# Weight-split buffers merged into the shared SBUF pool, deeper split lookahead in the expert phase, and the expert hidden-layer evacuation moved into the next block's value product

A Trainium2 kernel in Tile, reviewed for correctness before it was run.

## The reference

~~~python
import jax, jax.numpy as jnp
from jax import lax
import numpy as np
D_MODEL = 1024
BATCH = 1
SEQ = 256
DEPTH = 2
CHUNK = 64
MEM_LEN = 256
HEAD_GROUP = 64
A_WIDTH = 384
B_WIDTH = 320
C_WIDTH = 320
MIX_WIDTH = A_WIDTH + B_WIDTH + C_WIDTH
N_MIX_GROUPS = MIX_WIDTH // HEAD_GROUP
C_GROUPS = C_WIDTH // HEAD_GROUP
A_KERNEL = 31
B_KERNEL = 3
GMLP_BLOCK = 128
PROJ_WIDTH = 2 * A_WIDTH + 3 * B_WIDTH + 2 * C_WIDTH
X_HEADS = 4
X_HEAD_DIM = D_MODEL // X_HEADS
D_FF = 2816
N_EXPERTS = 8
TOP_K = 2
D_EXPERT = 3584
N_DENSE = (DEPTH + 1) // 2
N_MOE = DEPTH // 2
EPS = 1e-6
kernel_name = "hybrid_conv_gmlp_moe_encoder"
def rmsnorm(x, g):
    xf = x.astype(jnp.float32)
    y = xf * lax.rsqrt(jnp.mean(xf * xf, axis=-1, keepdims=True) + EPS)
    return (y * g.astype(jnp.float32)).astype(x.dtype)
def layernorm(x, g, b):
    xf = x.astype(jnp.float32)
    mu = jnp.mean(xf, axis=-1, keepdims=True)
    xc = xf - mu
    var = jnp.mean(xc * xc, axis=-1, keepdims=True)
    y = xc * lax.rsqrt(var + EPS) * g.astype(jnp.float32) + b.astype(jnp.float32)
    return y.astype(x.dtype)
def causal_depthwise_conv(x, w):
    k, c = w.shape
    return lax.conv_general_dilated(
        x, w[:, None, :], window_strides=(1,), padding=[(k - 1, 0)],
        dimension_numbers=("NWC", "WIO", "NWC"), feature_group_count=c)
def chunk_spatial_gate(u, v, ws, bias):
    bsz, s, c = v.shape
    n_blocks = s // GMLP_BLOCK
    chunk_id = jnp.arange(GMLP_BLOCK) // CHUNK
    mask = chunk_id[:, None] >= chunk_id[None, :]
    ws = jnp.where(mask[None], ws, jnp.zeros((), ws.dtype))
    vb = v.reshape(bsz, n_blocks, GMLP_BLOCK, C_GROUPS, HEAD_GROUP)
    mixed = jnp.einsum("gij,bnjgc->bnigc", ws, vb) + bias.T[None, None, :, :, None]
    return u * mixed.reshape(bsz, s, c)
def hybrid_mixer(xn, w_in, conv_a_w, conv_a_b, ln_a_g, ln_a_b, conv_b_w,
                 ln_c_g, ln_c_b, gmlp_ws, gmlp_b, mix_out_g, w_mix_out):
    z = xn @ w_in
    splits = [A_WIDTH, 2 * A_WIDTH, 2 * A_WIDTH + B_WIDTH,
              2 * A_WIDTH + 2 * B_WIDTH, 2 * A_WIDTH + 3 * B_WIDTH]
    a_val, a_gate, b_gate, c_gate, b_in, c_z = jnp.split(z, splits, axis=-1)
    ya = a_val * jax.nn.sigmoid(a_gate)
    ya = causal_depthwise_conv(ya, conv_a_w) + conv_a_b
    ya = jax.nn.silu(layernorm(ya, ln_a_g, ln_a_b))
    yb = b_gate * causal_depthwise_conv(c_gate * b_in, conv_b_w)
    c_z = jax.nn.gelu(c_z)
    c_u, c_v = jnp.split(c_z, 2, axis=-1)
    c_v = layernorm(c_v, ln_c_g, ln_c_b)
    yc = chunk_spatial_gate(c_u, c_v, gmlp_ws, gmlp_b)
    y = jnp.concatenate([ya, yb, yc], axis=-1)
    bsz, s, _ = y.shape
    y = rmsnorm(y.reshape(bsz, s, N_MIX_GROUPS, HEAD_GROUP),
                mix_out_g.reshape(N_MIX_GROUPS, HEAD_GROUP)).reshape(bsz, s, MIX_WIDTH)
    return y @ w_mix_out
def memory_cross_attention(xn, memn, w_xq, w_xkv, w_xo):
    bsz, s, _ = xn.shape
    m = memn.shape[1]
    q = (xn @ w_xq).reshape(bsz, s, X_HEADS, X_HEAD_DIM)
    k, v = jnp.split(memn @ w_xkv, 2, axis=-1)
    k = k.reshape(bsz, m, X_HEADS, X_HEAD_DIM)
    v = v.reshape(bsz, m, X_HEADS, X_HEAD_DIM)
    scores = jnp.einsum("bshd,bmhd->bhsm", q, k).astype(jnp.float32) * (X_HEAD_DIM ** -0.5)
    p = jax.nn.softmax(scores, axis=-1).astype(v.dtype)
    o = jnp.einsum("bhsm,bmhd->bshd", p, v).reshape(bsz, s, D_MODEL)
    return o @ w_xo
def swiglu(x, w_gate, w_up, w_down):
    return (jax.nn.silu(x @ w_gate) * (x @ w_up)) @ w_down
def moe_swiglu(xn, w_router, w_gate, w_up, w_down):
    bsz, s, d = xn.shape
    xt = xn.reshape(-1, d)
    logits = (xt @ w_router).astype(jnp.float32)
    top_vals, top_idx = lax.top_k(logits, TOP_K)
    top_w = jax.nn.softmax(top_vals, axis=-1)
    combine = jnp.sum(jax.nn.one_hot(top_idx, N_EXPERTS, dtype=jnp.float32) * top_w[..., None], axis=1)
    combine = combine.astype(xn.dtype)
    y = jnp.zeros_like(xt)
    for e in range(N_EXPERTS):
        y = y + combine[:, e:e + 1] * swiglu(xt, w_gate[e], w_up[e], w_down[e])
    return y.reshape(bsz, s, d)
def setup_inputs(seed: int = 0) -> dict:
    key = jax.random.key(seed)
    ks = jax.random.split(key, 32)
    f32 = jnp.float32
    def nrm(k, shape, scale):
        return jax.random.normal(k, shape, f32) * scale
    def gain(k, shape):
        return 1.0 + 0.02 * jax.random.normal(k, shape, f32)
    return {
        "x": nrm(ks[0], (BATCH, SEQ, D_MODEL), 1.0),
        "mem": nrm(ks[1], (BATCH, MEM_LEN, D_MODEL), 1.0),
        "norm_mix_g": gain(ks[2], (DEPTH, D_MODEL)),
        "w_in": nrm(ks[3], (DEPTH, D_MODEL, PROJ_WIDTH), D_MODEL ** -0.5),
        "conv_a_w": nrm(ks[4], (DEPTH, A_KERNEL, A_WIDTH), A_KERNEL ** -0.5),
        "conv_a_b": nrm(ks[5], (DEPTH, A_WIDTH), 0.02),
        "ln_a_g": gain(ks[6], (DEPTH, A_WIDTH)),
        "ln_a_b": nrm(ks[7], (DEPTH, A_WIDTH), 0.02),
        "conv_b_w": nrm(ks[8], (DEPTH, B_KERNEL, B_WIDTH), B_KERNEL ** -0.5),
        "ln_c_g": gain(ks[9], (DEPTH, C_WIDTH)),
        "ln_c_b": nrm(ks[10], (DEPTH, C_WIDTH), 0.02),
        "gmlp_ws": nrm(ks[11], (DEPTH, C_GROUPS, GMLP_BLOCK, GMLP_BLOCK), GMLP_BLOCK ** -0.5),
        "gmlp_b": 1.0 + nrm(ks[12], (DEPTH, C_GROUPS, GMLP_BLOCK), 0.1),
        "mix_out_g": gain(ks[13], (DEPTH, MIX_WIDTH)),
        "w_mix_out": nrm(ks[14], (DEPTH, MIX_WIDTH, D_MODEL), MIX_WIDTH ** -0.5),
        "norm_x_g": gain(ks[15], (DEPTH, D_MODEL)),
        "norm_mem_g": gain(ks[16], (DEPTH, D_MODEL)),
        "w_xq": nrm(ks[17], (DEPTH, D_MODEL, D_MODEL), D_MODEL ** -0.5),
        "w_xkv": nrm(ks[18], (DEPTH, D_MODEL, 2 * D_MODEL), D_MODEL ** -0.5),
        "w_xo": nrm(ks[19], (DEPTH, D_MODEL, D_MODEL), D_MODEL ** -0.5),
        "norm_ffn_g": gain(ks[20], (DEPTH, D_MODEL)),
        "ffn_w_gate": nrm(ks[21], (N_DENSE, D_MODEL, D_FF), D_MODEL ** -0.5),
        "ffn_w_up": nrm(ks[22], (N_DENSE, D_MODEL, D_FF), D_MODEL ** -0.5),
        "ffn_w_down": nrm(ks[23], (N_DENSE, D_FF, D_MODEL), D_FF ** -0.5),
        "moe_router": nrm(ks[24], (N_MOE, D_MODEL, N_EXPERTS), D_MODEL ** -0.5),
        "moe_w_gate": nrm(ks[25], (N_MOE, N_EXPERTS, D_MODEL, D_EXPERT), D_MODEL ** -0.5),
        "moe_w_up": nrm(ks[26], (N_MOE, N_EXPERTS, D_MODEL, D_EXPERT), D_MODEL ** -0.5),
        "moe_w_down": nrm(ks[27], (N_MOE, N_EXPERTS, D_EXPERT, D_MODEL), D_EXPERT ** -0.5),
        "norm_final_g": gain(ks[28], (D_MODEL,)),
    }
def reference(x, mem, norm_mix_g, w_in, conv_a_w, conv_a_b, ln_a_g, ln_a_b, conv_b_w,
              ln_c_g, ln_c_b, gmlp_ws, gmlp_b, mix_out_g, w_mix_out, norm_x_g, norm_mem_g,
              w_xq, w_xkv, w_xo, norm_ffn_g, ffn_w_gate, ffn_w_up, ffn_w_down,
              moe_router, moe_w_gate, moe_w_up, moe_w_down, norm_final_g):
    h = x
    for layer in range(DEPTH):
        h = h + hybrid_mixer(rmsnorm(h, norm_mix_g[layer]), w_in[layer], conv_a_w[layer],
                             conv_a_b[layer], ln_a_g[layer], ln_a_b[layer], conv_b_w[layer],
                             ln_c_g[layer], ln_c_b[layer], gmlp_ws[layer], gmlp_b[layer],
                             mix_out_g[layer], w_mix_out[layer])
        h = h + memory_cross_attention(rmsnorm(h, norm_x_g[layer]), rmsnorm(mem, norm_mem_g[layer]),
                                       w_xq[layer], w_xkv[layer], w_xo[layer])
        hn = rmsnorm(h, norm_ffn_g[layer])
        i = layer // 2
        if layer % 2 == 0:
            h = h + swiglu(hn, ffn_w_gate[i], ffn_w_up[i], ffn_w_down[i])
        else:
            h = h + moe_swiglu(hn, moe_router[i], moe_w_gate[i], moe_w_up[i], moe_w_down[i])
    return rmsnorm(h, norm_final_g)
_drawn_inputs = setup_inputs
def setup_inputs(seed=0):
    import zlib
    import numpy as np
    out = dict(_drawn_inputs(seed))
    spreads = {}
    factors = {'ln_c_g': 3.771,
     'ln_c_b': 3.247,
     'norm_x_g': 8.0,
     'norm_mem_g': 3.846,
     'norm_final_g': 7.483,
     'norm_ffn_g': 3.169}
    for name, (base, spread) in spreads.items():
        noise = np.random.default_rng([zlib.crc32(name.encode()), seed]).standard_normal(out[name].shape)
        drawn = base * np.exp(spread * noise) if base else spread * noise
        out[name] = __import__('jax').numpy.asarray(drawn.astype(out[name].dtype))
    for name, factor in factors.items():
        out[name] = (out[name] * factor).astype(out[name].dtype)
    return out
~~~

## The kernel before

This version passed the check below.

Parts that the change does not touch are left out, as marked.

~~~python
import contextlib
import numpy as np
import concourse.bass as bass
from concourse import mybir
F32 = mybir.dt.float32
F32R = mybir.dt.float32r
BF16 = mybir.dt.bfloat16
I32 = mybir.dt.int32
AF = mybir.ActivationFunctionType
OP = mybir.AluOpType
AX = mybir.AxisListType
SP_ = mybir.EngineType.SP
P = 128
D = 1024
S = 256
NT = S // P
KC = D // P
AW, BW, CW = 384, 320, 320
AK, BK = 31, 3
HEADS = 4
FF = 2816
NE = 8
FE = 3584
EPS = 1e-6
RSQRT_SEED = 1597463007.0
C_MIX, C_X, C_MEM, C_FFN, C_OUT = 0, 8, 16, 24, 32
C_AW, C_AB, C_BW, C_GB = 40, 133, 136, 145
NCC = 150
KORD = [6, 7, 4, 5, 3, 0, 1, 2]
ORDER = ["L 13 s b k a 4 k 5 k m 8 g 11 r k k 41 k 68 k 30 x t k 183 v1000 v8 33",
         "7 b s a k k k 4 m g 23 k k r k 42 k 86 v 31 t 14 v4 66"]
TAPS = [(3, 4, 1), (3, 4, 2)]
SCALE_A = [1, 1]
ATTEND = ["q0 q1 S0 q2 S1 T0 q3 O0 T1 S2 S3 O1.T2.T3.O2.O3.",
          "q0 q1 S0 q2 T0 S1 q3 T1 O0 S2 S3 O1..T2 T3.O2 O3.."]
FULL = ["1111111110001100", "0110001111101100"]
SPL = [(j * 512, min(512, FF - j * 512)) for j in range((FF + 511) // 512)]
KEPT = 2
R_BUFS = 16
M_BUFS = 8
SPLIT_BUFS = 3
SPLIT_AHEAD = 3
HALF = 64
SMALL = 4
LEAD = 3
NJ = FE // 512
SMALL_BUFS = 24
def trunk(tc, x, xt_in, mem, mt_in, wa, wb, wc, wl0, wk1, wl1, wff, wmoe, cc, tk, moec, ident_d, gfin, out):
    nc = tc.nc
    PE, ACT, DVE, POOL = nc.tensor, nc.scalar, nc.vector, nc.gpsimd
    with contextlib.ExitStack() as c:
        c.enter_context(tc.manual_schedule())
        cp = c.enter_context(tc.tile_pool(name="cp", bufs=1))
        rp = c.enter_context(tc.tile_pool(name="rp", bufs=R_BUFS))
        mp = c.enter_context(tc.tile_pool(name="mp", bufs=M_BUFS))
        hp = c.enter_context(tc.tile_pool(name="hp", bufs=SPLIT_BUFS))
        sp = c.enter_context(tc.tile_pool(name="sp", bufs=SMALL_BUFS))
        pp = c.enter_context(tc.tile_pool(name="pp", bufs=8, space=bass.MemoryType.PSUM))
        n_ = [0]
        def nm(s):
            n_[0] += 1
            return f"{s}{n_[0]}"
        def R(shape, dt=F32, s="r"):
            return rp.tile(shape, dt, name=nm(s), tag="r")
        def M(shape, dt=F32, s="m"):
            return mp.tile(shape, dt, name=nm(s), tag="m")
        def T(shape, dt=F32):
            return sp.tile(shape, dt, name=nm("t"), tag="t")
        def mm(s="mm"):
            return pp.tile([P, 512], F32, name=nm(s), tag="mm")
        h = [cp.tile([P, D], F32, name=f"h{t}") for t in range(NT)]
        ident = cp.tile([P, P], F32, name="ident")
        cct = cp.tile([P, 2 * NCC], F32, name="cct")
        warm = sp.tile([P, 1], F32, name="warm", tag="t")
# ... lines 75 to 90 left out
        def pop(n):
            while n and bg:
                q = bg.pop(0)
                q.pop(0)()
# ... lines 95 to 97 left out
        class Stream:
            def __init__(self, srcs, ahead):
                self.src = srcs
                self.parts = [(i, j, w, f) for i, (_, w, full) in enumerate(srcs) for j, f in enumerate(full)]
                self.ahead = ahead
                self.raw, self.split, self.nd, self.ns, self.i = {}, {}, 0, 0, 0
                self.tiles = {}
                self.wide = False
            def dma(self, upto, then=None):
                while self.nd < min(upto, len(self.src)):
                    a, w, full = self.src[self.nd]
                    n = len(full)
                    r = R([P, n * w], s="w")
                    if callable(a):
                        a = a()
                    if self.nd:
                        nc.sync.dma_start(out=r, in_=a)
                    else:
                        for j in range(n):
                            nc.sync.dma_start(out=r[:, j * w:(j + 1) * w], in_=a[:, j * w:(j + 1) * w])
                            if then and j == 0:
                                then()
                    self.raw[self.nd] = r
                    self.nd += 1
            def do_split(self):
                c, j, w, full = self.parts[self.ns]
                self.dma(c + 1)
                if full:
                    self.split[self.ns] = self.raw[c][:, j * w:(j + 1) * w]
                    self.ns += 1
                    self.dma(c + self.ahead)
                    return
                n = len(self.src[c][2])
                if c not in self.tiles:
                    self.tiles = {c: (hp.tile([P, n * w], F32R, name=nm("hi"), tag="hi"),
                                      hp.tile([P, n * w], F32R, name=nm("lo"), tag="lo"))}
                hi, lo = self.tiles[c]
                m = n - j if self.wide else 1
                ws = slice(j * w, (j + m) * w)
                r = self.raw[c][:, ws]
                ACT.activation(hi[:, ws], r, AF.Copy)
                DVE.tensor_tensor(lo[:, ws], r, hi[:, ws].bitcast(F32), op=OP.subtract)
                for i in range(j, j + m):
                    ws = slice(i * w, (i + 1) * w)
                    self.split[self.ns] = hi[:, ws], lo[:, ws]
                    self.ns += 1
                self.dma(c + self.ahead)
            def get(self, held=0):
                i = self.i
                c0 = self.parts[i - held][0]
                while (self.ns < min(i + 1 + SPLIT_AHEAD, len(self.parts))
                       and self.parts[self.ns][0] < c0 + SPLIT_BUFS):
                    self.do_split()
                self.i += 1
                return self.split.pop(i)
            def many(self, n):
                return [self.get(held=j) for j in range(n)]
        def mm3(ps, ah, al, bh, bl, start, stop):
            PE.matmul(ps, ah, bh, start=start, stop=False)
            PE.matmul(ps, ah, bl, start=False, stop=False)
            PE.matmul(ps, al, bh, start=False, stop=stop)
        def tok(t):
            return slice(t * P, (t + 1) * P)
        def rsqrt(v, n):
            y, vh = T([P, n]), T([P, n])
            DVE.tensor_scalar(y.bitcast(I32), v.bitcast(I32), -0.5, RSQRT_SEED, op0=OP.mult, op1=OP.add)
            DVE.tensor_scalar(vh, v, -0.5, None, op0=OP.mult)
            a = T([P, n])
            for _ in range(3):
                pop(1)
# ... lines 168 to 177 left out
        class Rms:
            def __init__(self, src):
                self.src = src
                self.nt = len(src)
                self.ss = T([P, self.nt, 2])
            def sq(self, t, n):
# ... lines 184 to 190 left out
            def all(self):
# ... lines 192 to 194 left out
                return self.r()
        def evict_hl(hi, lo, ps):
            ACT.activation(hi, ps, AF.Copy)
            DVE.tensor_tensor(lo, ps, hi.bitcast(F32), op=OP.subtract)
        def evict_bank(items):
            for hi, lo, ps, g in items:
                ACT.activation(hi, ps, AF.Copy, scale=g)
            for hi, lo, ps, g in items:
                DVE.scalar_tensor_tensor(lo, ps, g, hi.bitcast(F32), op0=OP.mult, op1=OP.subtract)
        class XT:
            def __init__(self, s="xt"):
                self.t = [R([P, 2, 4, S], F32R, s=s) for _ in range(2)]
            def hi(self, k, sl=slice(None)):
                return self.t[k // 4][:, 0, k % 4, sl]
            def lo(self, k, sl=slice(None)):
                return self.t[k // 4][:, 1, k % 4, sl]
        def transpose_in(xt, xs, l, gcol, ks):
            for k0 in range(0, len(ks), 2):
                kk = ks[k0:k0 + 2]
                ps = mm().rearrange("p (k s) -> p k s", k=2)
                for j, k in enumerate(kk):
                    for t in range(NT):
                        PE.transpose(ps[:, j, tok(t)], xs[:, t, k * P:(k + 1) * P], ident)
                evict_bank([(xt.hi(k), xt.lo(k), ps[:, j, :], col(l, gcol + k)) for j, k in enumerate(kk)])
        class Norm:
            def __init__(self, l, gcol, split=True, more=()):
# ... lines 221 to 224 left out
            def T(self, t, k0s=(0, 4)):
                for k0 in k0s:
# ... lines 227 to 231 left out
                    if self.split:
                        evict_bank([(self.xt.hi(k, tok(t)), self.xt.lo(k, tok(t)), p_, g) for k, p_, g in src])
                    else:
                        for k, p_, g in src:
                            if k0:
                                ev = lambda k=k, p_=p_, g=g: DVE.tensor_scalar(
                                    self.xf[:, k, tok(t)], p_, g, None, op0=OP.mult)
                                if t:
# ... lines 240 to 244 left out
            def load(self, raw, k0, k1):
                ks = range(k0, k1)
                gs = [col(self.l, self.g + k) for k in ks]
                for k, g in zip(ks, gs):
                    ACT.activation(self.xt.hi(k), raw[:, k, :], AF.Copy, scale=g)
                for k, g in zip(ks, gs):
                    DVE.scalar_tensor_tensor(self.xt.lo(k), raw[:, k, :], g, self.xt.hi(k).bitcast(F32),
                                             op0=OP.mult, op1=OP.subtract)
            def stats(self):
                self.rms.sq(1, 1)
                self.r = self.rms.r()
        def proj_cm(st, xt, ps):
            wh, wl = st.get()
            for k in range(KC):
                w = slice(k * P, (k + 1) * P)
                mm3(ps, wh[:, w], wl[:, w], xt.hi(k), xt.lo(k), k == 0, k == KC - 1)
        def residual(accs, t, n):
            w = slice(n * 512, (n + 1) * 512)
            DVE.tensor_tensor(h[t][:, w], accs[t][n], h[t][:, w], op=OP.add)
        def out_parts(parts, ks, accs, src, first, last, nxt):
            for t in range(NT):
                for n in range(2):
                    w = slice(n * 512, (n + 1) * 512)
                    for i, k in enumerate(ks):
                        a, b = src(k, t)
                        mm3(accs[t][n], a, b, parts[i][0][:, w], parts[i][1][:, w],
                            first and i == 0, last and i == len(ks) - 1)
                    if last:
                        residual(accs, t, n)
                        if t == 1 and n == 0:
                            nxt.T(0)
                        if (t, n) != (1, 1):
                            nxt.rms.sq(t, n)
        def banks():
            return [[mm("acc") for _ in range(2)] for _ in range(NT)]
        def project_out(st, order, src, nxt, hook):
            accs = banks()
            for i, k in enumerate(order[:-3]):
                hook(i)
                out_parts([st.get()], [k], accs, src, i == 0, False, None)
            hook(KC - 3)
            out_parts(st.many(3), order[-3:], accs, src, False, True, nxt)
        mct = cp.tile([P, 256], F32, name="mct")
        rb = mct[:, 0:S]
# ... lines 289 to 306 left out
        class KV:
# ... lines 308 to 317 left out
            def keep_split(self, c):
                hi, lo = R([P, 2, 1024], F32R, s="khi"), R([P, 2, 1024], F32R, s="klo")
                for j in range(2):
                    ACT.activation(hi[:, j], self.raw[:, j], AF.Copy)
                    DVE.tensor_tensor(lo[:, j], self.raw[:, j], hi[:, j].bitcast(F32), op=OP.subtract)
                    self.kept[2 + 2 * c + j] = hi[:, j], lo[:, j]
            def load(self):
                self.mt = R([P, KC, S], s="mt")
# ... lines 326 to 333 left out
            def k_block(self, st):
# ... lines 335 to 342 left out
                for k in range(KC):
                    ks = slice(k * P, (k + 1) * P)
                    if type(w) is tuple:
                        mm3(self.kps[:, d, :], w[0][:, ks], w[1][:, ks], self.ms.hi(k), self.ms.lo(k),
                            k == 0, k == KC - 1)
                    else:
# ... lines 349 to 352 left out
            def split_m(self, halves=(0, 1)):
                if halves[0] == 0:
                    self.ms = XT("ms")
                for i in halves:
# ... lines 357 to 359 left out
                    DVE.tensor_tensor(t[:, 1], src, t[:, 0].bitcast(F32), op=OP.subtract)
            def v_head(self, st, mid=None):
                hd = self.nv
                self.nv += 1
                if hd % 2 == 0:
                    self.v[hd // 2] = R([P, 2, 2, NT, S], F32R, s="v")
                ps = mm().rearrange("p (t s) -> p t s", t=2)
                parts = st.many(2)
                for t in range(NT):
                    for k in range(KC):
                        p_ = parts[k // 4]
                        w = slice((k % 4) * S, (k % 4 + 1) * S)
                        if type(p_) is tuple:
                            mm3(ps[:, t, :], self.ms.hi(k, tok(t)), self.ms.lo(k, tok(t)),
                                p_[0][:, w], p_[1][:, w], k == 0, k == KC - 1)
                        else:
                            PE.matmul(ps[:, t, :], self.mt[:, k, tok(t)], p_[:, w], start=k == 0, stop=k == KC - 1)
                    if t == 0 and mid:
                        mid()
                v = self.v[hd // 2]
                evict_hl(v[:, 0, hd % 2], v[:, 1, hd % 2], ps)
# ... lines 381 to 384 left out
        def token_group(st, xt, nb, width, per, taps, hooks):
            ps = [[mm("z") for _ in range(nb)] for _ in range(NT)]
            for i in range(KC // per):
                wh, wl = st.get()
                pop(taps)
                for t in range(NT):
                    for b in range(nb):
                        for j in range(per):
                            k = i * per + j
                            w = slice((j * nb + b) * width, (j * nb + b + 1) * width)
                            mm3(ps[t][b][:, 0:width], xt.hi(k, tok(t)), xt.lo(k, tok(t)),
                                wh[:, w], wl[:, w], k == 0, k == KC - 1)
                if i in hooks:
                    hooks[i]()
            return [[b[:, 0:width] for b in row] for row in ps]
        def mixer(l, st, kv, norm, start):
# ... lines 401 to 419 left out
            def tap(dst, src, k, n, wc, bc=None):
                w = col(l, wc + k)[0:n]
                if k:
                    return lambda: DVE.scalar_tensor_tensor(dst, src[:, k:k + S], w, dst, op0=OP.mult, op1=OP.add)
                if bc is None:
                    return lambda: ACT.activation(dst, src[:, 0:S], AF.Copy, scale=w)
                return lambda: ACT.activation(dst, src[:, 0:S], AF.Identity, scale=w, bias=col(l, bc)[0:n])
            def a_block(i, hooks):
                z = token_group(st, xt, 1, 2 * P, 4, TAPS[l][0], hooks)
# ... lines 429 to 475 left out
            def ln(dst, src, g, b, on_dve):
# ... lines 477 to 496 left out
                return stats, affine
            def group_rms(c0, n, on_act):
                ng = n // 64
                ss = T([P, NT * ng])
# ... lines 501 to 673 left out
        class Step:
            ahead = before = mid = nxt = half = done = None
        def up(st, s, accs, mid=None):
            np_ = s.w // 128
            per = 1024 // s.w
# ... lines 679 to 684 left out
            if mid:
                parts = st.many(np_)
                for t in range(NT):
                    for i in range(np_):
                        part(i, *parts[i], t)
                        if t == 0 and i == np_ // 2 - 1:
                            mid()
            else:
                for i in range(np_):
# ... lines 694 to 696 left out
        def act_T(s):
            s.ah, s.al = [], []
            both = R([P, NT, 2, 512], F32R, s="ah")
            for t in range(NT):
# ... lines 701 to 706 left out
                s.al.append(al)
        def down(st, s, hook=None):
            nf = s.w // P
            if s.first:
# ... lines 711 to 718 left out
            for f in range(nf):
                wh, wl = st.get()
                for t in range(NT):
                    for n in range(2):
                        w = slice(n * 512, (n + 1) * 512)
                        mm3(accs[t][n], *src(f, t), wh[:, w], wl[:, w], s.first and f == 0, False)
                if f == nf // 2 - 1 and hook:
                    hook()
        def swiglu(st, steps):
            prev = None
            for s in steps:
                if s.before:
                    s.before()
                g = [mm() for _ in range(NT)]
                up(st, s, g, s.mid)
                s.a = []
                for t in range(NT):
                    a = M([P, 512], s="a")
                    ACT.activation(a[:, 0:s.w], g[t][:, 0:s.w], AF.Silu, scale=s.r(t))
                    s.a.append(a)
                if prev:
                    act_T(prev)
                u = [mm() for _ in range(NT)]
                up(st, s, u)
                for t in range(NT):
                    a, b = s.a[t][:, 0:s.w], u[t][:, 0:s.w]
                    DVE.scalar_tensor_tensor(a, b, s.r(t), a, op0=OP.mult, op1=OP.mult)
                if prev:
                    down(st, prev, None if s is not steps[-1] else lambda: act_T(s))
                prev = s
            down(st, prev)
        def dense_ffn(st, norm, nxt, before):
            box = {}
            steps = []
            def first_mid():
                norm.T(1)
                table(AF.Silu)
                norm.stats()
            for i, (c0, w) in enumerate(SPL):
                s = Step()
                s.w, s.box = w, box
                s.x = lambda k, t: (norm.xt.hi(k, tok(t)), norm.xt.lo(k, tok(t)))
                s.r = lambda t: norm.r[:, t:t + 1]
                s.first, s.last = i == 0, i == len(SPL) - 1
                if i == 0:
                    s.mid = first_mid
                s.before = before.get(i)
                if s.last:
                    s.nxt = nxt
                steps.append(s)
            swiglu(st, steps)
        iota = mct[:, 128:256]
        twice = cp.tile([P, HALF], F32, name="twice")
        tri = cp.tile([P, 2, P], BF16, name="tri")
# ... lines 773 to 779 left out
        def route(norm):
# ... lines 781 to 817 left out
            slot = cp.tile([P, NT, NE], F32, name="slot")
            DVE.scalar_tensor_tensor(slot, pos, 1.0, sel, op0=OP.add, op1=OP.mult)
            comb = cp.tile([P, NT, NE], F32, name="comb")
            nmax = cp.tile([P, 1], I32, name="nmax")
            a, dm, ex, w1, w2 = T([P, NT, NE]), T([P, NT, 1]), T([P, NT]), T([P, NT]), T([P, NT])
            slotp = cp.tile([P, NT, NE], F32, name="slotp")
            combp = cp.tile([P, NT, NE], F32, name="combp")
            which = cp.tile([P, NE], I32, name="which")
            bases = cp.tile([P, NE], F32, name="bases")
            no = NE - 1
            sel7 = cp.tile([P, no, no], F32, name="sel7")
# ... lines 829 to 913 left out
        class Place:
            def __init__(self, run, i, small):
                self.run, self.i, self.small = run, i, small
                self.n = HALF if small else P
            def gather(self):
                i, n = self.i, self.n
# ... lines 920 to 942 left out
                def back():
# ... lines 944 to 947 left out
                    ACT.activation(self.scat, ps[:, 0:S], AF.Copy)
                return [one_hot] + [lambda k=k: block(k) for k in range(0, KC, 512 // n)] + [back]
            def prepare(self):
                first, *rest = self.gather()
# ... lines 952 to 964 left out
                DVE.scalar_tensor_tensor(h[t][:, w], ps, self.run.comb[:, t, self.i:self.i + 1], h[t][:, w],
                                         op0=OP.mult, op1=OP.add)
            def done(self):
                later.append(lambda: None)
                for n in range(2):
                    for t in range(NT):
                        later.append(lambda t=t, n=n: self.part(t, n))
        class Block:
            def __init__(self, st, place, j):
                self.st, self.place, self.first, self.last = st, place, j == 0, j == NJ - 1
                self.small = place.small
            def product(self, x, out, items, first, last):
                if self.small:
                    ops = [(x[:, f].rearrange("p i s -> p (i s)"), it[i]) for i in range(2) for f, *it in items]
                else:
                    ops = [(x[:, f, i], w) for f, wh, wl in items for i, w in ((0, wh), (0, wl), (1, wh))]
                for i, (a, w) in enumerate(ops):
                    PE.matmul(out, a, w, start=first and i == 0, stop=last and i == len(ops) - 1)
            def up(self, out):
                for c in range(2):
                    items = []
                    for i, (wh, wl) in enumerate(self.st.many(2)):
                        items += [(4 * c + 2 * i + q, wh[:, q * 512:(q + 1) * 512], wl[:, q * 512:(q + 1) * 512])
                                  for q in range(2)]
                    self.product(self.place.xg, out, items, c == 0, c == 1)
            def copy(self, ps):
                m = M([P, 512], s="gu")
                ACT.activation(m, ps, AF.Copy)
                return m
            def turn(self, m):
                n = self.place.n
                ps = mm()
                for f in range(4):
                    w = m[:, f * P:(f + 1) * P]
                    if self.small:
                        PE.matmul(ps[:, f * n:(f + 1) * n], w, twice, start=True, stop=True)
                    else:
                        PE.transpose(ps[:, f * n:(f + 1) * n], w, ident)
                return ps[:, 0:4 * n]
            def gate(self):
                g = mm()
                self.up(g)
                if self.small:
                    self.g = self.copy(g)
                else:
                    self.a = M([P, 512], s="a")
                    ACT.activation(self.a, g, AF.Silu)
            def value(self):
                u = mm()
                self.up(u)
                if self.small:
                    self.u = self.copy(u)
                else:
                    DVE.tensor_tensor(self.a, u, self.a, op=OP.mult)
            def gated(self):
                if self.small:
                    ps = self.turn(self.g)
                    self.a = M([P, 4 * HALF], s="a")
                    ACT.activation(self.a, ps, AF.Silu)
            def hidden(self):
                n = self.place.n
                if self.small:
                    ps = self.turn(self.u)
                    self.hl = M([P, 4, 2, n], F32R, s="hl")
                    DVE.tensor_tensor(self.a, ps, self.a, op=OP.mult)
                    v = self.a.rearrange("p (f s) -> p f s", f=4)
                else:
                    v = self.turn(self.a).rearrange("p (f s) -> p f s", f=4)
                    self.hl = R([P, 4, 2, n], F32R, s="hl")
                hi, lo = self.hl[:, :, 0], self.hl[:, :, 1]
                ACT.activation(hi, v, AF.Copy)
                DVE.tensor_tensor(lo, v, hi.bitcast(F32), op=OP.subtract)
            def down(self, hook=None, end=None):
                p = self.place
                if self.first:
                    p.acc = [mm("acc") for _ in range(2)]
                for c in range(2):
                    parts = self.st.many(2)
                    for n in range(2):
                        w = slice(n * 512, (n + 1) * 512)
                        items = [(2 * c + i, wh[:, w], wl[:, w]) for i, (wh, wl) in enumerate(parts)]
                        self.product(self.hl, p.acc[n], items, self.first and c == 0, self.last and c == 1)
                        if self.last and c == 1:
                            p.half(n, p.acc[n])
                    if c == 0 and hook:
                        hook()
                if self.last:
                    (end or p.done)()
        class Run:
# ... lines 1054 to 1058 left out
                self.saved.append(R([P, NT, D], s="hs"))
                for t in range(NT):
                    ACT.activation(self.saved[0][:, t, :], h[t], AF.Copy)
            def blocks(self, st, steps, before):
                fin = Final()
                prev = None
                todo = [Block(st, p, j) for p, j in steps]
                for i, b in enumerate(todo):
                    last = i == len(todo) - 1
                    if i in before:
                        before[i]()
                    if last:
                        fin.load()
                    b.gate()
                    pe_later()
                    if prev:
                        prev.hidden()
                    pe_later()
                    b.value()
                    pe_later()
                    b.gated()
                    if prev:
                        prev.down(b.hidden if last else None)
                    pe_later()
                    prev = b
                while later:
                    pe_later()
                table(AF.Sqrt)
                prev.down(end=lambda: fin.all(prev.place.part))
        def merged():
            large = [(p, j) for p in [0] + list(range(1 + SMALL, NE)) for j in range(NJ)]
            small = [(p, j) for p in range(1, 1 + SMALL) for j in range(NJ)]
            order = large[:LEAD]
            for i in range(max(len(large) - LEAD, len(small))):
                order += small[i:i + 1] + large[LEAD + i:LEAD + i + 1]
            return order
        def chunks(order, at):
            src = []
            for i, (p, j) in enumerate(order):
                src += [at(p, 6 * j + c) for c in range(4)]
                if i:
                    q, k = order[i - 1]
                    src += [at(q, 6 * k + c) for c in (4, 5)]
            q, k = order[-1]
            src += [at(q, 6 * k + c) for c in (4, 5)]
            return [(a, 1024, (False, False)) for a in src]
        where = {}
        def dynamic(p, i):
            if not p:
                return wmoe[0, i]
            def ap():
                if p not in where:
                    where[p] = nc.values_load(where["tile"][0:1, p:p + 1], engines=[SP_], min_val=1, max_val=NE - 1)
                return wmoe[bass.ds(where[p], 1), i].rearrange("o p w -> (o p) w")
            return ap
        def moe(st, routed, weights, sort, combine):
            slot, comb, slotp, combp, which, bases, nmax, r, saved = routed
            where["tile"] = which
            order = merged()
            run = Run(slotp, combp, r, saved)
            places = [Place(run, p, 1 <= p <= SMALL) for p in range(NE)]
            places[0].run = Run(slot, comb, r, saved)
            st.wide = True
            first = places[0].gather()
            later.append(first.pop())
            later.append(combine)
            for i, f in enumerate(first):
                f()
                if i == 0:
                    for _ in range(2):
                        st.do_split()
                    weights()
                    sort()
            st.ahead = R_BUFS - 7
            before = {}
            at = {x: i for i, x in enumerate(order)}
            def add(i, f):
                before.setdefault(i, []).append(f)
            add(LEAD, run.save)
            for p in range(1, NE):
                add(max(1, at[p, 0] - 3), places[p].prepare)
            run.blocks(st, [(places[p], j) for p, j in order],
                       {i: lambda fs=fs: [f() for f in fs] for i, fs in before.items()})
        def moe_rest(routed):
            slot, comb, slotp, combp, which, bases, nmax, r, saved = routed
            here = T([P, NT, NE])
            DVE.tensor_tensor(here, slot, bases.unsqueeze(1).to_broadcast([P, NT, NE]), op=OP.subtract)
            run = Run(here, comb, r, saved)
            places = [Place(run, p, False) for p in range(NE)]
            order = [(p, j) for p in range(NE) for j in range(NJ)]
            st = Stream(chunks(order, lambda p, i: wmoe[p, i]), R_BUFS - 7)
            st.wide = True
            for f in places[0].gather():
                f()
            run.blocks(st, [(places[p], j) for p, j in order],
                       {NJ * p - 1: places[p].prepare for p in range(1, NE)})
        def seq(a, n, w, full=None):
            full = full or (False,) * (n * a.shape[0])
            return [(a[i], w, full[i * n:(i + 1) * n]) for i in range(a.shape[0])]
        def group(l):
            return seq(wa[l], 2, 1024) + seq(wb[l], 2, 3 * BW) + seq(wc[l], 2, 2 * CW)
        def rest(l, a):
            f = tuple(x == "1" for x in FULL[l])
            n = l * KEPT
            f = f[2 * (l + n):14] + (False,) * 8 + f[14:16] + (False,) * 16
            return seq(a[n:], 2, 1024, f)
        one = (FULL[1][0] == "1",), (FULL[1][1] == "1",)
        st = Stream(group(0) + rest(0, wl0) + seq(wff, 2, 1024) + seq(wk1[0:1], 1, 1024, one[0]) + group(1)
                    + seq(wk1[1:2], 1, 1024, one[1]) + rest(1, wl1) + chunks(merged(), dynamic), 3)
        st.dma(2, load_first)
        load_rest()
# ... lines 1170 to 1183 left out
        attention(0, st, kv, norm, nxt)
        st.ahead = 4
        kv1 = KV(1)
        norm, nxt = nxt, Norm(1, C_MIX)
        steps = {0: [kv1.load], 1: [kv1.prep], 2: [kv1.split_m]}
        for c in range(KEPT):
            steps.setdefault(c + 1, []).append(lambda c=c: kv1.keep_load(c))
            steps.setdefault(c + 2, []).insert(0, lambda c=c: kv1.keep_split(c))
        dense_ffn(st, norm, nxt, {i: lambda fs=fs: [f() for f in fs] for i, fs in steps.items()})
        st.ahead = 3
        load_moe()
        norm = nxt
        def start1():
            kv1.k_block(st)
            table(AF.Sigmoid)
            norm.T(1)
            norm.stats()
        norm = mixer(1, st, kv1, norm, start1)
        nxt = Norm(1, C_FFN, split=False)
        attention(1, st, kv1, norm, nxt)
        st.ahead = R_BUFS - 2
        routed, *pieces = route(nxt)
        moe(st, routed, *pieces)
        nv = nc.values_load(routed[6][0:1, 0:1], min_val=0, max_val=S)
        with tc.If(nv > P):
            moe_rest(routed)
def _halves(blocks):
    a = np.stack(blocks)
    n = a.shape[0]
    return np.ascontiguousarray(a.reshape(n // 2, 2, P, 1024).transpose(0, 2, 1, 3).reshape(n // 2, P, 2048))
def _cm(w, cols):
    return w[:, cols].reshape(KC, P, P).transpose(1, 0, 2).reshape(P, 1024)
def _groups(a):
    w = a["w_in"]
    ga = np.stack([_halves([
        np.concatenate([w[l][:, o + i * P:o + (i + 1) * P] for o in (0, AW)], 1)
        .reshape(2, 4, P, 2 * P)[g].transpose(1, 0, 2).reshape(P, 1024)
        for i in range(3) for g in range(2)]) for l in range(2)])
    out = [ga]
    for c0, n in ((2 * AW, 3 * BW), (2 * AW + 3 * BW, 2 * CW)):
        v = w[:, :, c0:c0 + n]
        out.append(np.ascontiguousarray(
            v.reshape(2, KC // 2, 2, P, n).transpose(0, 1, 3, 2, 4).reshape(2, KC // 2, P, 2 * n)))
# ... lines 1227 to 1244 left out
def _ffn_blocks(wg, wu, wd, spl):
    def up(w, c0, n):
        per = 1024 // n
        b = w[:, c0:c0 + n].reshape(KC // per, per, P, n)
        return [b[i].transpose(1, 0, 2).reshape(P, 1024) for i in range(KC // per)]
    def dn(c0, n):
        return [wd[c0 + f * P:c0 + (f + 1) * P] for f in range(n // P)]
    return [(up(wg, c0, n), up(wu, c0, n), dn(c0, n)) for c0, n in spl]
def _pipeline(steps):
    blocks = []
    prev = None
    for g, u, d in steps:
        blocks += g + u
        if prev is not None:
            blocks += prev
        prev = d
    return blocks + prev
def _layout(a):
    a = {k: np.asarray(v) for k, v in a.items()}
# ... lines 1264 to 1273 left out
    for e in range(NE):
        steps = _ffn_blocks(a["moe_w_gate"][0, e], a["moe_w_up"][0, e], a["moe_w_down"][0, e],
                            [(j * 512, 512) for j in range(NJ)])
        moe.append(_halves([b for s in steps for p in s for b in p]))
    f["wmoe"] = np.stack(moe)
    cc = np.zeros((2, P, NCC), np.float32)
    tk = np.zeros((2, P, 2048), np.float32)
# ... lines 1281 to 1307 left out
_INS = ["x", "x_t", "mem", "mem_t", "wa", "wb", "wc", "wl0", "wk1", "wl1", "wff", "wmoe", "cc", "tk", "moec", "ident", "gfin"]
_OUTS = [((S, D), "float32")]
def kernel(**inputs):
    import concourse.bacc as _bacc
    import concourse.tile as _tile
    from concourse.bass_utils import run_bass_kernel_spmd as _run
    laid = _layout(inputs)
    nc = _bacc.Bacc("TRN2", target_bir_lowering=False, num_devices=1)
    arrays, args = {}, []
    for name in _INS:
        a = np.ascontiguousarray(laid[name])
        arrays[f"in_{name}_dram"] = a
        args.append(nc.dram_tensor(f"in_{name}_dram", a.shape, mybir.dt.from_np(a.dtype), kind="ExternalInput").ap())
    for i, (shape, dtype) in enumerate(_OUTS):
        dt = mybir.dt.from_np(np.dtype(dtype))
        args.append(nc.dram_tensor(f"out_{i}_dram", shape, dt, kind="ExternalOutput").ap())
# ... lines 1324 to 1328 left out
~~~

## The change

The separate pool for the hi/lo halves of split weights is removed and its six 8 KiB slots are given to the shared pool, so raw weights, split weights and activations draw on one set of 22 slots. In the expert phase the stream can then hold five split chunks instead of three and needs fewer raw chunks in flight. The hi/lo evacuation of the previous block's hidden activations moves into the middle of the current block's value product. TensorE then has matmuls to run while ScalarE and VectorE produce those halves.

~~~diff
--- before.py
+++ after.py
@@ -35,12 +35,13 @@
           "q0 q1 S0 q2 T0 S1 q3 T1 O0 S2 S3 O1..T2 T3.O2 O3.."]
 FULL = ["1111111110001100", "0110001111101100"]
 SPL = [(j * 512, min(512, FF - j * 512)) for j in range((FF + 511) // 512)]
 KEPT = 2
-R_BUFS = 16
+R_BUFS = 22
 M_BUFS = 8
-SPLIT_BUFS = 3
-SPLIT_AHEAD = 3
+SPLIT_BUFS, SPLIT_AHEAD = 3, 3
+WIDE_BUFS, WIDE_AHEAD = 5, 8
+WIDE_LOAD = 5
 HALF = 64
 SMALL = 4
 LEAD = 3
 NJ = FE // 512
@@ -52,9 +53,8 @@
         c.enter_context(tc.manual_schedule())
         cp = c.enter_context(tc.tile_pool(name="cp", bufs=1))
         rp = c.enter_context(tc.tile_pool(name="rp", bufs=R_BUFS))
         mp = c.enter_context(tc.tile_pool(name="mp", bufs=M_BUFS))
-        hp = c.enter_context(tc.tile_pool(name="hp", bufs=SPLIT_BUFS))
         sp = c.enter_context(tc.tile_pool(name="sp", bufs=SMALL_BUFS))
         pp = c.enter_context(tc.tile_pool(name="pp", bufs=8, space=bass.MemoryType.PSUM))
         n_ = [0]
         def nm(s):
@@ -128,10 +128,10 @@
                     self.dma(c + self.ahead)
                     return
                 n = len(self.src[c][2])
                 if c not in self.tiles:
-                    self.tiles = {c: (hp.tile([P, n * w], F32R, name=nm("hi"), tag="hi"),
-                                      hp.tile([P, n * w], F32R, name=nm("lo"), tag="lo"))}
+                    self.tiles = {c: (R([P, n * w], F32R, s="hi"),
+                                      R([P, n * w], F32R, s="lo"))}
                 hi, lo = self.tiles[c]
                 m = n - j if self.wide else 1
                 ws = slice(j * w, (j + m) * w)
                 r = self.raw[c][:, ws]
@@ -144,10 +144,10 @@
                 self.dma(c + self.ahead)
             def get(self, held=0):
                 i = self.i
                 c0 = self.parts[i - held][0]
-                while (self.ns < min(i + 1 + SPLIT_AHEAD, len(self.parts))
-                       and self.parts[self.ns][0] < c0 + SPLIT_BUFS):
+                ahead, bufs = (WIDE_AHEAD, WIDE_BUFS) if self.wide else (SPLIT_AHEAD, SPLIT_BUFS)
+                while self.ns < min(i + 1 + ahead, len(self.parts)) and self.parts[self.ns][0] < c0 + bufs:
                     self.do_split()
                 self.i += 1
                 return self.split.pop(i)
             def many(self, n):
@@ -979,10 +979,12 @@
                 else:
                     ops = [(x[:, f, i], w) for f, wh, wl in items for i, w in ((0, wh), (0, wl), (1, wh))]
                 for i, (a, w) in enumerate(ops):
                     PE.matmul(out, a, w, start=first and i == 0, stop=last and i == len(ops) - 1)
-            def up(self, out):
+            def up(self, out, mid=None):
                 for c in range(2):
+                    if c and mid:
+                        mid()
                     items = []
                     for i, (wh, wl) in enumerate(self.st.many(2)):
                         items += [(4 * c + 2 * i + q, wh[:, q * 512:(q + 1) * 512], wl[:, q * 512:(q + 1) * 512])
                                   for q in range(2)]
@@ -1008,11 +1010,11 @@
                     self.g = self.copy(g)
                 else:
                     self.a = M([P, 512], s="a")
                     ACT.activation(self.a, g, AF.Silu)
-            def value(self):
+            def value(self, mid=None):
                 u = mm()
-                self.up(u)
+                self.up(u, mid)
                 if self.small:
                     self.u = self.copy(u)
                 else:
                     DVE.tensor_tensor(self.a, u, self.a, op=OP.mult)
@@ -1021,17 +1023,16 @@
                     ps = self.turn(self.g)
                     self.a = M([P, 4 * HALF], s="a")
                     ACT.activation(self.a, ps, AF.Silu)
             def hidden(self):
+                if self.small:
+                    DVE.tensor_tensor(self.a, self.turn(self.u), self.a, op=OP.mult)
+                else:
+                    self.a = self.turn(self.a)
+            def parts(self):
                 n = self.place.n
-                if self.small:
-                    ps = self.turn(self.u)
-                    self.hl = M([P, 4, 2, n], F32R, s="hl")
-                    DVE.tensor_tensor(self.a, ps, self.a, op=OP.mult)
-                    v = self.a.rearrange("p (f s) -> p f s", f=4)
-                else:
-                    v = self.turn(self.a).rearrange("p (f s) -> p f s", f=4)
-                    self.hl = R([P, 4, 2, n], F32R, s="hl")
+                self.hl = (M if self.small else R)([P, 4, 2, n], F32R, s="hl")
+                v = self.a.rearrange("p (f s) -> p f s", f=4)
                 hi, lo = self.hl[:, :, 0], self.hl[:, :, 1]
                 ACT.activation(hi, v, AF.Copy)
                 DVE.tensor_tensor(lo, v, hi.bitcast(F32), op=OP.subtract)
             def down(self, hook=None, end=None):
@@ -1073,13 +1074,16 @@
                     pe_later()
                     if prev:
                         prev.hidden()
                     pe_later()
-                    b.value()
+                    b.value(prev and prev.parts)
                     pe_later()
                     b.gated()
+                    def hidden():
+                        b.hidden()
+                        b.parts()
                     if prev:
-                        prev.down(b.hidden if last else None)
+                        prev.down(hidden if last else None)
                     pe_later()
                     prev = b
                 while later:
                     pe_later()
@@ -1128,9 +1132,9 @@
                     for _ in range(2):
                         st.do_split()
                     weights()
                     sort()
-            st.ahead = R_BUFS - 7
+            st.ahead = WIDE_LOAD
             before = {}
             at = {x: i for i, x in enumerate(order)}
             def add(i, f):
                 before.setdefault(i, []).append(f)
@@ -1145,9 +1149,9 @@
             DVE.tensor_tensor(here, slot, bases.unsqueeze(1).to_broadcast([P, NT, NE]), op=OP.subtract)
             run = Run(here, comb, r, saved)
             places = [Place(run, p, False) for p in range(NE)]
             order = [(p, j) for p in range(NE) for j in range(NJ)]
-            st = Stream(chunks(order, lambda p, i: wmoe[p, i]), R_BUFS - 7)
+            st = Stream(chunks(order, lambda p, i: wmoe[p, i]), WIDE_LOAD)
             st.wide = True
             for f in places[0].gather():
                 f()
             run.blocks(st, [(places[p], j) for p, j in order],
@@ -1200,9 +1204,9 @@
             norm.stats()
         norm = mixer(1, st, kv1, norm, start1)
         nxt = Norm(1, C_FFN, split=False)
         attention(1, st, kv1, norm, nxt)
-        st.ahead = R_BUFS - 2
+        st.ahead = 6 * LEAD - 4
         routed, *pieces = route(nxt)
         moe(st, routed, *pieces)
         nv = nc.values_load(routed[6][0:1, 0:1], min_val=0, max_val=S)
         with tc.If(nv > P):
~~~

## The check

The check is the build for the chip, then a run in the instruction-level simulator with its race detector on. The run must end, and the outputs must be finite and agree with the reference within bounds. The ways it can end:

A. it passes
B. a data race: two accesses to the same memory (SBUF, PSUM or DRAM) that nothing orders, a PSUM bank conflict among them
C. a semaphore race: a wait that different increments can meet, or an increment or clear that is not ordered with a wait and can change what the wait sees
D. deadlock or hang: instructions wait on each other for ever, whether the build finds the cycle, the simulator stops, or the run times out
E. NaN or inf turns up in an output or on the way
F. wrong values: finite, but they differ from the reference by more than the check allows
G. a read of memory that was never written or still holds another tile's data, or an access out of bounds
H. the build refuses the kernel: no space, an operand or instruction that the hardware rules do not allow, or a check of the builder such as low-precision accumulation
I. the chip stops the program with an error

## The review, before the run

**Space.** The old pools held 16 `r` slots plus 3 slots for each of the `hi` and `lo` tags, all 8 KiB. That is 176 KiB, and 22 × 8 KiB is also 176 KiB. No split tile exceeds `[P, 2048]` fp32, so the slot size does not grow. Of the visible code, only the two replaced allocations used `hp`.

**Phases before the experts.** With `wide` false, `get` still uses 3 and 3, and the load-ahead values 3 and 4 are unchanged. The old demand of at most 16 `r` tiles plus 6 split tiles fits 22. The `held` argument still keeps the three-part projection from splitting past tiles it has yet to read.

**Static and dynamic chunks.** `6 * LEAD - 4` is 14, the old value. The two `do_split` calls in `moe` finish chunk 2 and load up to chunk 15. The first chunk that needs `which` is 16 (4 + 6 + 6), and it is requested only after `sort()`.

**Expert steady state.** At current chunk c, chunks c to c+4 are split, taking 10 slots. With `WIDE_LOAD` 5, four raw chunks are live, for 14 in all. The old code had 8 live raw chunks in 16 slots, so eight slots remain for other tiles in both versions. The gathered inputs (two current, one coming), `hs` and one or two `hl` fit in those eight.

**Expert start, the place that deserves the least trust.**
- After the two `do_split` calls, raws 3..15 (13) and split chunks 0..2 (6) are live. The first gathered input, apparently in this pool, makes 20.
- The first wide `get` splits chunks 3 and 4 before any block-0 matmul is emitted. Chunk 3 brings the count to 22.
- Raw 3 is then released and the `hi` of chunk 4 takes its slot. The `lo` of chunk 4 is the 23rd tile in program order.
- That `lo` must wait for chunk 0's tiles, whose last readers are the first gate matmuls.
- Those matmuls need only `xg`, chunk 0 and a PSUM bank. All their inputs come from earlier instructions on ScalarE and VectorE, and they need no later `r` tile. VectorE waits on TensorE, and these matmuls wait only on earlier VectorE instructions, not on that `lo`, so there is no cycle.
- It would be a build-time deadlock only if `manual_schedule` demanded a free slot in strict global code order.
- At c = 1 the count is 10 + 11 + 1 = 22, and after that it falls.

**`hidden` and `parts`.** Block 0 has `prev` as None, so no `mid` runs. From then on `parts` runs before chunk c = 1 of the value product, and `prev.down` reads `hl` after it. In the last block the local `hidden` calls both, after `gated`, so `hl` exists for the final `down`. The closure over `b` is used in the same trip.

**PSUM.** A large block's `self.a` now remains a PSUM view through half of `value`. The worst count is 4 accumulators, one `turn` bank, one deferred item and one value bank: 7 of 8. Tile orders the two evacuation reads and the bank's reuse.

**M pool.** The small `hl` is allocated later than before, and `u` is already released by then. The gate, product and `hl` tiles visible here take about four of the eight slots.

**Overflow path.** `moe_rest` starts an empty stream: 10 split, 4 raw, `hs`, two inputs and up to two `hl` make 19.

**Reads and layout.** `hi` and `lo` are written per part or per chunk, and only written columns are read. `hl` is fully written. `turn` fills all 512 columns of a large block's bank.

**Numerics.** Operations, operands and accumulation order are unchanged, and each first matmul still carries `start`. The 2 KiB bank clearing described in the Trainium skill's "PSUM — Partial Sum Buffer" meets no new shared accumulating bank.

The one-slot excess looks like a stall on VectorE rather than a cycle.

Chances: A 0.58, B 0.02, C 0.01, D 0.30, E 0.01, F 0.02, G 0.02, H 0.03, I 0.01

Forecast: A

## The result

The version passed the check.

## An earlier try

An earlier version of this change read memory that it had not written, or went out of bounds:

~~~text
RuntimeError: Attempt to read data for sbuf tensor which_5674 (id: 594) accessed memory that's uninitialized
~~~

From that version to this one:

~~~diff
--- before.py
+++ after.py
@@ -1199,19 +1199,19 @@
         norm = nxt
         def start1():
             kv1.k_block(st)
             table(AF.Sigmoid)
             norm.T(1)
             norm.stats()
         norm = mixer(1, st, kv1, norm, start1)
         nxt = Norm(1, C_FFN, split=False)
         attention(1, st, kv1, norm, nxt)
-        st.ahead = 6 * LEAD - 3
+        st.ahead = 6 * LEAD - 4
         routed, *pieces = route(nxt)
         moe(st, routed, *pieces)
         nv = nc.values_load(routed[6][0:1, 0:1], min_val=0, max_val=S)
         with tc.If(nv > P):
             moe_rest(routed)
 def _halves(blocks):
     a = np.stack(blocks)
     n = a.shape[0]
     return np.ascontiguousarray(a.reshape(n // 2, 2, P, 1024).transpose(0, 2, 1, 3).reshape(n // 2, P, 2048))
~~~

## Which parts matter

Each of these was run through the same check:

- the change without its part at lines 56 to 133 (from `hp = c.enter_context(tc.tile_pool(name="hp", bufs=SPLIT_BUFS))`) of the kernel before: was refused by the build ("ValueError: Not enough space for pool "hp" with 48 kb per partition, max_allocated=0 in MemoryType.SB. There was 3.84375 kb per partition left /   Pool allocated at kernel.py:57 /   line 1330, in kernel: trunk(tc, *args)")

## Why

**Space.** The 22 shared slots are affordable only because `hp` is gone. The run that left out the part at lines 56 to 133 was refused with `Not enough space for pool "hp" with 48 kb per partition`. Those 48 KiB are the six 8 KiB split tiles, and 16 + 6 = 22 uses the same 176 KiB. The same message reports 3.84375 KiB left, so a 23rd slot of 8 KiB would not have fitted either (inferred, not run).

**Prefetch against routing.** This is the tightest place that a run decides.
- `merged()` puts three blocks of expert place 0 first, and `chunks` gives them 4 + 6 + 6 = 16 chunks, numbers 0 to 15. Chunk 16 belongs to place 1, so `dynamic` calls `nc.values_load(where["tile"][0:1, p:p + 1], ...)` on `which`.
- In `moe`, the loop runs `st.do_split()` twice, then `weights()` and `sort()`. The last projection's `many(3)` leaves chunk 0 already split, so the two calls split chunks 1 and 2.
- The second call ends in `self.dma(c + self.ahead)` with c = 2. With `6 * LEAD - 4` = 14, the bound is 16 and chunk 15 is the last one loaded.
- With 15, the bound is 17 and chunk 16 is loaded before `sort()`. The earlier try had `6 * LEAD - 3` and stopped on `which_5674` being uninitialised.
- The margin is therefore zero chunks. Keeping the old expression `R_BUFS - 2` with 22 slots would give 20, which also requests chunk 16 before `sort()` (not run).

**Steady slot count.** At chunk c, `WIDE_AHEAD` and `WIDE_BUFS` let chunks c to c+4 be split, which is 10 slots. `WIDE_LOAD` then keeps raw chunks c+5 to c+8, 4 more. That leaves 8 of 22, and the old code also left 8 of 16. If the lookahead had stayed at `R_BUFS - 7`, now 15, raw chunks alone would take 14 slots beside the 10 (not run).

**Expert start.** Before the first wide `get`, 13 raw chunks and 6 split tiles are live, and the gathered input probably makes 20. That `get` splits chunks 3 and 4, so the `lo` of chunk 4 is a 23rd tile unless chunk 0 has been released.
- In code order this `lo` comes first and chunk 0's last gate matmuls come after it.
- So, if the count of 20 holds, the VectorE instruction waits on those matmuls. The matmuls need chunk 0 and inputs written earlier, so nothing waits back on that `lo`.
- The build accepted the kernel and the run ended, so there is no cycle.
- Whether the wait really occurs is not shown, because the gather's allocation is left out.

**The delayed evacuation.** For a large block, `self.a = self.turn(self.a)` now keeps a PSUM bank until `parts` runs. `b.value(prev and prev.parts)` calls `parts` before the second of the value product's two chunks, and `prev.down` follows in the same trip, so `hl` is written before it is read. The last block has no following `value`, so its local `hidden` calls `b.hidden()` and `b.parts()`. Passing only `b.hidden` there would leave the final `down` without `hl` (not run). The operands and their order are unchanged, so the numbers stay as before.

**Not settled.** Nothing shows whether `nv > P` held, so `moe_rest` may have been built without being executed. No timing is shown, so the gain is unknown.

## On a chip

The pass gives no evidence about speed on a chip; nothing shown settles it. In `parts`, ScalarE and VectorE both read the same `turn` bank of a large block. The Trainium skill's page "PSUM — Partial Sum Buffer" says two engines on one bank and quadrant at once raise an error and spoil data, and by the code VectorE's subtract needs `hi` from ScalarE, which keeps the two reads apart.

## The review in hindsight

The forecast was right. Two steps decided it. The first is "The first chunk that needs `which` is 16 (4 + 6 + 6), and it is requested only after `sort()`", which the earlier try confirms by failing one chunk further on. The second is the handling of the 23rd tile: the review placed the `lo` of chunk 4 ahead of chunk 0's last readers in code order and then showed that those matmuls need nothing later. The space count of 176 KiB also matches the refusal in the run with the part left out.

One omission remains. The review counted the load bound correctly, up to chunk 15 with 16 the first that needs `which`, but did not say outright that this leaves no spare chunk. It spent its doubt on the slot excess, while the earlier try shows that one chunk more at the load bound breaks the kernel.

## What to carry to other kernels

When a pool is resized, recheck every constant that was derived from its size, because a lookahead can also guard a data dependency. Here the prefetch had to stop no later than just before the first load whose address comes from a tile that a later call writes, and one chunk more read that tile uninitialised. When two pools are merged, add up slots × size against the old total and recount the live tiles at the phase change as well as in the steady state. For any excess, check whether the tiles that must be released have readers that depend on the waiting instruction, directly or through an engine's in-order queue.
